# A change to a kernel

A Trainium2 kernel in Tile for eight cores. Each change is traced through the code before it is run; then its result is given, and at the end why.

## The inputs

From the reference program:

~~~python
D_MODEL = 2048
BATCH = 1
SEQ = 512
DEPTH = 1
D_MIX = D_MODEL
D_A = D_MIX // 2
D_B = D_MIX - D_A
N_HEADS_A = 8
HD_A = D_A // N_HEADS_A
N_GROUPS_B = 8
CHUNK = 128
CONV_W = 3
EMB_DIM = 33
N_BANDS = (EMB_DIM - 1) // 2
FILTER_ORDER = 64
DECAY_TARGET = 1e-2
FAST_DECAY_PCT = 0.3
SLOW_DECAY_PCT = 1.5
D_FF = 5504
D_IN = 2 * D_A + 3 * D_B
EPS = 1e-6
kernel_name = "hybrid_sgu_hyena_convglu_encoder"
_first_inputs = setup_float32
_narrow_inputs = setup_float32
~~~

The reference program's inputs, by name, type and shape, before any split over the cores:

~~~text
x: bfloat16 [1, 512, 2048]
norm1_g: bfloat16 [1, 2048]
w_in: bfloat16 [1, 2048, 5120]
sgu_norm_g: bfloat16 [1, 1024]
sgu_w: bfloat16 [1, 8, 128, 128]
sgu_b: bfloat16 [1, 8, 128]
hy_conv_w: bfloat16 [1, 3, 3072]
hy_conv_b: bfloat16 [1, 3072]
hy_f_w1: bfloat16 [1, 33, 64]
hy_f_b1: bfloat16 [1, 64]
hy_f_w2: bfloat16 [1, 64, 64]
hy_f_b2: bfloat16 [1, 64]
hy_f_w3: bfloat16 [1, 64, 64]
hy_f_b3: bfloat16 [1, 64]
hy_f_freq: bfloat16 [1, 64]
hy_f_wout: bfloat16 [1, 64, 2048]
hy_d_skip: bfloat16 [1, 1024]
outnorm_a_g: bfloat16 [1, 1024]
outnorm_b_g: bfloat16 [1, 1024]
w_out: bfloat16 [1, 2048, 2048]
norm2_g: bfloat16 [1, 2048]
ffn_w_up: bfloat16 [1, 2048, 11008]
ffn_dw_w: bfloat16 [1, 3, 5504]
ffn_dw_b: bfloat16 [1, 5504]
ffn_w_down: bfloat16 [1, 5504, 2048]
final_g: bfloat16 [2048]
~~~

## The kernel

This version passes the check below.

~~~python
import math
import numpy as np
import concourse.bass as bass
from concourse import mybir
F32 = mybir.dt.float32
BF = mybir.dt.bfloat16
ALU = mybir.AluOpType
ACT = mybir.ActivationFunctionType
AX = mybir.AxisListType
ALL = ("core_a", "core_b", "hbm")
GROUPS = [list(range(8))]
L = 512
D = 2048
DB = 1024
FF = 688
EPS = 1e-6
SPLIT = 254
def input_shard_spec():
    return {
        "sgu_norm_g": (None, ALL),
        "sgu_w": (None, ALL, None, None),
        "sgu_b": (None, ALL, None),
        "hy_d_skip": (None, ALL),
        "outnorm_a_g": (None, ALL),
        "outnorm_b_g": (None, ALL),
        "w_out": (None, None, ALL),
        "norm2_g": (None, ALL),
        "ffn_dw_w": (None, None, ALL),
        "ffn_dw_b": (None, ALL),
        "ffn_w_down": (None, ALL, None),
        "final_g": (ALL,),
    }
def _tables():
    f32 = np.float32
    t = np.linspace(0.0, 1.0, L, dtype=f32)[:, None]
    w = (f32(2.0 * math.pi / L) * np.arange(L, dtype=f32))[:, None]
    f = np.linspace(1e-4, 15, 16, dtype=f32)[None]
    z = np.concatenate([t, np.cos(f * w), -np.sin(f * w)], axis=-1).astype(f32)
    hi, lo = math.log(1e-2) / 0.3, math.log(1e-2) / 1.5
    deltas = np.abs(np.linspace(lo, hi, DB, dtype=f32))
    win = np.exp(-t * deltas[None]).astype(f32)
    winb = win.copy()
    winb[0] = 0.0
    window = np.stack([win.reshape(L, 8, 128), winb.reshape(L, 8, 128)], axis=2)
    n = np.arange(L, dtype=np.float64) + 0.5
    th = 2.0 * np.pi * np.outer(n, n) / 1024.0
    half = (np.pi * n / 1024.0).reshape(4, 128).T
    rot = np.concatenate([np.cos(half), np.sin(half), -np.sin(half)], axis=1).astype(f32)
    bf = mybir.dt.np(BF) if hasattr(mybir.dt, "np") else None
    if bf is None:
        import ml_dtypes
        bf = ml_dtypes.bfloat16
    return dict(
        zT=np.ascontiguousarray(np.concatenate([z.T, np.ones((1, L), f32)], axis=0)),
        window=window.astype(bf),
        ctab=np.cos(th).astype(bf),
        stab=np.sin(th).astype(bf),
        rot=np.ascontiguousarray(rot),
        ident=np.eye(128).astype(bf),
    )
def kernel(tc, ins, outs):
    from contextlib import ExitStack
    with ExitStack() as st:
        _body(tc, ins, outs, st)
def _body(tc, ins, outs, st):
    nc = tc.nc
    V, S, G, T, SP = nc.vector, nc.scalar, nc.gpsimd, nc.tensor, nc.sync
    tb = {k: nc.inline_tensor(v, name="tb_" + k) for k, v in _tables().items()}
    SYNC = mybir.DependencyInfo(mybir.DependencyClass.Sync, mybir.DependencyReason.DATA)
    keep = st.enter_context(tc.sbuf_pool(name="keep", bufs=1))
    ps = st.enter_context(tc.psum_pool(name="ps", bufs=8))
    def bank(dt=F32):
        return ps.tile([128, 512 if dt == F32 else 1024], dt, name="bank", tag="b")
    def sb(shape, dt, name, **kw):
        return keep.tile(shape, dt, name=name, **kw)
    def after(inst, dep):
        tc.add_manual_dep(inst.ins, dep.ins.name, SYNC, reason="pace")
    YA_t = sb([128, 4160], BF, "YA")
    YB_t = [sb([128, 2048], BF, f"YB{h}") for h in range(2)]
    X2_t = [sb([128, 8, 2, 260], BF, f"X2_{h}") for h in range(2)]
    def r8(ap):
        return ap.rearrange("p (r f) -> p r f", r=8)
    YA = r8(YA_t[:])
    YB = [r8(t[:]) for t in YB_t]
    OD = [r8(YA_t[:, 0:2048]), r8(YA_t[:, 2048:4096]), YB[0]]
    OD3 = [r8(YB_t[1][:, 0:1024]), r8(YB_t[1][:, 1024:2048])]
    FG = [X2_t[i // 2][:, :, i % 2, 0:258] for i in range(4)]
    ZS = sb([128, 8, 4], F32, "ZS")
    YSB = [sb([128, 8, 2], F32, f"YSB{h}") for h in range(2)]
    shared = [YA_t, *YB_t, *X2_t, ZS, *YSB]
    cc = st.enter_context(
        tc.collective(replica_groups=GROUPS, shared_outs=[t[:] for t in shared], sems=20)
    )
    sem_i = iter(cc.sems)
    st.enter_context(tc.manual_schedule())
    def allgather(dst, src):
        sem = next(sem_i)
        inc = cc.remote_dma_broadcast_einops(dst, src, remote_sem=sem, repeat="R p f -> S p R f")
        cc.wait_inc(sem, inc, acquire=[dst])
    def alltoall(dst, src):
        sem = next(sem_i)
        inc = cc.remote_dma_broadcast_einops(dst, src, remote_sem=sem, rearrange="R p S f -> S p R f")
        cc.wait_inc(sem, inc, acquire=[dst])
    x = ins["x"][0]
    xv = x.rearrange("(c p) d -> p c d", p=128)
    wi = ins["w_in"][0].rearrange("(k p) n -> p k n", p=128)
    wu = ins["ffn_w_up"][0].rearrange("(k p) n -> p k n", p=128)
    rowsG = sb([16, 128], BF, "rowsG")
    wf = sb([65, 3, 64], BF, "wf")
    frB = sb([65, 64], BF, "frB")
    zT = sb([34, 512], F32, "zT", tag="zT")
    ident = sb([128, 128], BF, "ident")
    xq = [sb([128, 4, 512], BF, f"xq{q}", tag=f"xq{q}") for q in range(4)]
    SP.dma_start(out=ident[:], in_=tb["ident"][:, :])
    SP.dma_start(out=xq[0][:], in_=xv[:, :, 0:512])
    SP.dma_start(out=rowsG[:], in_=ins["norm1_g"][0].rearrange("(k c) -> k c", c=128))
    SP.dma_start(out=xq[1][:], in_=xv[:, :, 512:1024])
    SP.dma_start(out=zT[:], in_=tb["zT"][:, :])
    SP.dma_start(out=xq[2][:], in_=xv[:, :, 1024:1536])
    wsrc = sb([128, 512], BF, "wsrc")
    V.memset(wsrc[:], 0.5)
    one = sb([128, 1], F32, "one")
    V.memset(one[:], 0.0)
    S.activation(one[:], one[:], ACT.Sin)
    hT = [sb([65, 512], F32, f"mlp_h{i}", tag=f"mlp_h{i}") for i in range(2)]
    for t in hT:
        V.memset(t[64:65, :], 1.0)
    G.dma_start(out=frB[:], in_=ins["hy_f_freq"][0].partition_broadcast(65))
    G.dma_start(out=wf[0:33, 0, :], in_=ins["hy_f_w1"][0])
    G.dma_start(out=wf[33:34, 0, :], in_=ins["hy_f_b1"][:, :])
    G.dma_start(out=wf[0:64, 1, :], in_=ins["hy_f_w2"][0])
    G.dma_start(out=wf[64:65, 1, :], in_=ins["hy_f_b2"][:, :])
    G.dma_start(out=wf[0:64, 2, :], in_=ins["hy_f_w3"][0])
    G.dma_start(out=wf[64:65, 2, :], in_=ins["hy_f_b3"][:, :])
    def warm(n, w=512):
        p = bank()
        for i in range(n):
            T.matmul(p[:, 0:w], lhsT=wsrc[:, 0:128], rhs=wsrc[:, 0:w], start=True, stop=True)
    pid = SP.partition_id()
    w5 = {}
    last = []
    def ld(out, in_, dep=2, extra=None):
        i = SP.dma_start(out=out, in_=in_)
        if dep and len(last) >= dep:
            after(i, last[-dep])
        if extra is not None:
            after(i, extra)
        last.append(i)
        return i
    def load_w(nm, blk, dep=2):
        t = sb([128, 16, 128], BF, "w_" + nm, tag="w_" + nm)
        src = wi[:, :, bass.ds(pid * 128 + blk * 1024, 128)]
        ld(t[:, 0:8, :], src[:, 0:8, :], dep)
        ld(t[:, 8:16, :], src[:, 8:16, :], dep)
        w5[nm] = t
    load_w("av", 1, 0)
    ld(xq[3][:], xv[:, :, 1536:2048], 0)
    load_w("v", 4, 0)
    hw = sb([64, 2, 128], BF, "hw")
    wo_f = ins["hy_f_wout"][0].rearrange("k (s n) -> k s n", s=2)
    ld(hw[:], wo_f[:, :, bass.ds(pid * 128, 128)], 0)
    win = sb([128, 4, 256], BF, "win", tag="win")
    ld(
        win[:],
        tb["window"].rearrange("(a p) r s c -> p a (r s c)", p=128)[:, :, bass.ds(pid * 256, 256)],
        0,
    )
    rowsC = sb([4, 3, 128], BF, "rowsC")
    ld(
        rowsC[0:3, :, :],
        ins["hy_conv_w"][0].rearrange("k (s n) -> k s n", s=3)[:, :, bass.ds(pid * 128, 128)],
        0,
    )
    ld(
        rowsC[3:4, :, :],
        ins["hy_conv_b"].rearrange("k (s n) -> k s n", s=3)[:, :, bass.ds(pid * 128, 128)],
        0,
    )
    load_w("x1", 3, 0)
    ctab = sb([128, 4, 512], BF, "ctab", tag="ctab")
    stab = sb([128, 4, 512], BF, "stab", tag="stab")
    ld(ctab[:], tb["ctab"].rearrange("(a p) f -> p a f", p=128), 3)
    ld(stab[:], tb["stab"].rearrange("(a p) f -> p a f", p=128), 3)
    load_w("au", 0)
    load_w("x0", 2)
    xown = sb([128, 4, 256], BF, "xown")
    ld(xown[:], xv[:, :, bass.ds(pid * 256, 256)])
    wo = sb([128, 16, 256], BF, "wo", tag="wo")
    wo_src = ins["w_out"][0].rearrange("(k p) n -> p k n", p=128)
    ld(wo[:, 0:8, :], wo_src[:, 0:8, :])
    ld(wo[:, 8:16, :], wo_src[:, 8:16, :])
    CUTS = ((0, 256), (256, 512), (512, 688))
    wg = sb([128, 16, FF], BF, "wg")
    def load_wg(i, extra=None):
        a, b = CUTS[i]
        for k in (0, 8):
            ld(wg[:, k : k + 8, a:b], wu[:, k : k + 8, bass.ds(pid * FF + a, b - a)], 2, extra)
    load_wg(0)
    ones_b = sb([128, 128], BF, "ones_b")
    G.memset(ones_b[:], 1.0)
    ones_f = sb([128, 128], F32, "ones_f")
    G.memset(ones_f[:], 1.0)
    mhalf = sb([128, 8], F32, "mhalf")
    G.memset(mhalf[:], -0.5)
    rowsB = sb([6, 128], BF, "rowsB")
    G.dma_start(out=rowsB[0:2, :], in_=ins["norm2_g"][0].rearrange("(k c) -> k c", c=128))
    for i, nm in enumerate(["sgu_norm_g", "hy_d_skip", "outnorm_a_g", "outnorm_b_g"]):
        G.dma_start(out=rowsB[2 + i : 3 + i, :], in_=ins[nm][:, :])
    rowsD = sb([4, FF], BF, "rowsD")
    G.dma_start(out=rowsD[0:3, :], in_=ins["ffn_dw_w"][0])
    G.dma_start(out=rowsD[3:4, :], in_=ins["ffn_dw_b"][:, :])
    sgw = sb([128, 128], BF, "sgw")
    G.dma_start(out=sgw[:], in_=ins["sgu_w"][0, 0])
    sgb = sb([128, 128], BF, "sgb")
    G.dma_start(out=sgb[:], in_=ins["sgu_b"][0, 0].partition_broadcast(128))
    rot = sb([128, 12], F32, "rot")
    G.dma_start(out=rot[:], in_=tb["rot"][:, :])
    gfin = sb([128, 256], BF, "gfin")
    G.dma_start(out=gfin[:], in_=ins["final_g"][:].partition_broadcast(128))
    def rsqrt_cols(src, scale, n, name):
        m = sb([128, n], F32, name + "_m")
        V.tensor_scalar(m[:], src, scale, EPS, ALU.mult, ALU.add)
        r = sb([128, n], F32, name)
        G.tensor_tensor(r[:], m[:], mhalf[:, 0:n], ALU.pow)
        return r
    def stat_cols(src, n, scale, name):
        s = sb([128, n], F32, name + "_t")
        V.tensor_reduce(s[:], src.rearrange("p r c -> p c r"), AX.X, ALU.add)
        return rsqrt_cols(s[:], scale, n, name)
    def spread_diag(cols, n, name):
        dg = sb([128, n, 128], F32, name + "_d", tag="dg")
        for c in range(n):
            V.tensor_scalar(dg[:, c, :], ident[:], cols[:, c : c + 1], None, ALU.mult)
        return dg
    def spread_mm(dg, n, name):
        p = bank()
        for c in range(n):
            T.matmul(p[:, c * 128 : (c + 1) * 128], lhsT=ones_f[:], rhs=dg[:, c, :], start=True, stop=True)
        out = sb([128, n * 128], F32, name)
        S.copy(out[:], p[:, 0 : n * 128])
        return out
    warm(8)
    pA = bank(BF)
    T.transpose(pA[:, 0:16], rowsG[:], ident[0:16, 0:16])
    colA = sb([128, 16], F32, "colA")
    V.tensor_copy(colA[:], pA[:, 0:16])
    xT = sb([128, 16, 512], BF, "xT", tag="xT")
    ssx = sb([128, 4, 4], F32, "ssx")
    def x_in(q):
        for kk in range(4):
            p = bank(BF)
            for c in range(4):
                T.transpose(p[:, c * 128 : (c + 1) * 128], xq[q][:, c, kk * 128 : (kk + 1) * 128], ident[:])
            k = q * 4 + kk
            V.tensor_scalar(xT[:, k, :], p[:, 0:512], colA[:, k : k + 1], None, ALU.mult)
        for c in range(4):
            if c == 3 and q == 3:
                jv = sb([128, 512], BF, "junkv", tag="junkv")
                V.scalar_tensor_tensor(
                    jv[:], xq[q][:, c, :], 1.0, xq[q][:, c, :], ALU.mult, ALU.mult, accum_out=ssx[:, c, q : q + 1]
                )
            else:
                junk = sb([128, 512], BF, "junk", tag="junk")
                S.activation(junk[:], xq[q][:, c, :], ACT.Square, accum_out=ssx[:, c, q : q + 1])
    fw = sb([65, 3, 64], F32, "fw")
    MAGIC = 12582912.0
    h3 = sb([64, 512], BF, "mlp_h2")
    mlp_in = [zT, hT[0], hT[1]]
    mlp_out = [hT[0], hT[1], h3]
    def mlp_prep(i):
        n = 34 if i == 0 else 65
        V.scalar_tensor_tensor(
            fw[0:n, i, :], wf[0:n, i, :], 1.0 / (2.0 * math.pi), frB[0:n, :], ALU.mult, ALU.mult
        )
    def mlp(i):
        n = 34 if i == 0 else 65
        p = bank()
        T.matmul(p[0:64, :], lhsT=fw[0:n, i, :], rhs=mlp_in[i][0:n, :], start=True, stop=True)
        kk = sb([64, 512], F32, "mlp_k", tag="mlp_k")
        V.tensor_scalar(kk[:], p[0:64, :], MAGIC, MAGIC, ALU.add, ALU.subtract)
        u = sb([64, 512], F32, "mlp_u", tag="mlp_u")
        V.tensor_tensor(u[:], p[0:64, :], kk[:], ALU.subtract)
        S.activation(mlp_out[i][0:64, :], u[:], ACT.Sin, scale=2.0 * math.pi * (1.0 - 2e-7))
    pav = [bank() for _ in range(4)]
    def av(q):
        for c in range(4):
            for k in range(4 * q, 4 * q + 4):
                T.matmul(
                    pav[c][:, 0:128],
                    lhsT=xT[:, k, c * 128 : (c + 1) * 128],
                    rhs=w5["av"][:, k, :],
                    start=k == 0,
                    stop=k == 15,
                )
    x_in(0)
    x_in(1)
    warm(2)
    x_in(2)
    mlp_prep(0)
    warm(1)
    mlp(0)
    av(0)
    av(1)
    mlp_prep(1)
    mlp_prep(2)
    x_in(3)
    mlp(1)
    av(2)
    av(3)
    p_v = bank()
    def chan_part(p, nm, ks):
        for k in ks:
            T.matmul(p[:], lhsT=w5[nm][:, k, :], rhs=xT[:, k, :], start=k == 0, stop=k == 15)
    chan_part(p_v, "v", range(0, 4))
    ssx1 = sb([128, 4], F32, "ssx1")
    V.tensor_reduce(ssx1[:], ssx[:], AX.X, ALU.add)
    r1 = rsqrt_cols(ssx1[:], 1.0 / D, 4, "r1")
    mlp(2)
    dg1 = spread_diag(r1, 4, "R1")
    chan_part(p_v, "v", range(4, 10))
    R1 = spread_mm(dg1, 4, "R1")
    pB = bank(BF)
    T.transpose(pB[:, 0:6], rowsB[:], ident[0:6, 0:6])
    for s in range(3):
        T.transpose(pB[:, 8 + 4 * s : 12 + 4 * s], rowsC[:, s, :], ident[0:4, 0:4])
    for i in range(6):
        w = 128 if i < 5 else 48
        T.transpose(pB[0:w, 24 + 4 * i : 28 + 4 * i], rowsD[:, i * 128 : i * 128 + w], ident[0:4, 0:4])
    T.transpose(pB[:, 128:256], sgw[:], ident[:])
    colB = sb([128, 48], F32, "colB")
    V.tensor_copy(colB[:, 0:6], pB[:, 0:6])
    V.tensor_copy(colB[:, 8:20], pB[:, 8:20])
    V.tensor_copy(colB[:, 24:44], pB[:, 24:44])
    V.tensor_copy(colB[0:48, 44:48], pB[0:48, 44:48])
    sgT = sb([128, 128], BF, "sgT")
    V.tensor_copy(sgT[:], pB[:, 128:256])
    g2c, sgn_g, dsk, oga, ogb = colB[:, 0:2], colB[:, 2:3], colB[:, 3:4], colB[:, 4:5], colB[:, 5:6]
    def cw(s, k):
        return colB[:, 8 + 4 * s + k : 9 + 4 * s + k]
    def dw(i, k, w=128):
        return colB[0:w, 24 + 4 * i + k : 25 + 4 * i + k]
    chan_part(p_v, "v", range(10, 16))
    gv = sb([128, 4, 128], F32, "gv", tag="gv")
    zss = sb([128, 4], F32, "zss")
    for c in range(4):
        S.activation(gv[:, c, :], pav[c][:, 0:128], ACT.Gelu, scale=r1[:, c : c + 1])
    for c in range(4):
        j2 = sb([128, 128], F32, "j2", tag="j2")
        S.activation(j2[:], gv[:, c, :], ACT.Square, accum_out=zss[:, c : c + 1])
    allgather(ZS[:], zss[:])
    hfb = sb([128, 4, 256], F32, "hfb", tag="xq0")
    hab = sb([128, 4, 256], BF, "hab", tag="hab")
    AB = sb([128, 4, 256], BF, "AB", tag="AB")
    def conv_ops(s, pre, o, t0, t1, slot):
        a = sb([128, 512], F32, "cva", tag=slot)
        V.tensor_scalar(a[:, t0:t1], pre[:, 1 + t0 : 1 + t1], cw(s, 1), cw(s, 3), ALU.mult, ALU.add)
        V.scalar_tensor_tensor(a[:, t0:t1], pre[:, t0:t1], cw(s, 0), a[:, t0:t1], ALU.mult, ALU.add)
        V.scalar_tensor_tensor(o[:, t0:t1], pre[:, 2 + t0 : 2 + t1], cw(s, 2), a[:, t0:t1], ALU.mult, ALU.add)
    def pre_tile(nm):
        pre = sb([128, 514], BF, "pre_" + nm, tag="pre_" + nm)
        V.memset(pre[:, 0:1], 0.0)
        V.memset(pre[:, 513:514], 0.0)
        return pre
    pre_v, pre_x1, pre_x0 = pre_tile("v"), pre_tile("x1"), pre_tile("x0")
    bv = sb([128, 512], BF, "bv")
    bx1 = sb([128, 512], BF, "bx1")
    bx0 = sb([128, 512], F32, "bx0")
    for c in range(4):
        p = bank()
        T.matmul(
            p[:, 0:256],
            lhsT=h3[:, c * 128 : (c + 1) * 128],
            rhs=hw[:].rearrange("k s n -> k (s n)"),
            start=True,
            stop=True,
        )
        V.tensor_tensor(hfb[:, c, :], p[:, 0:256], win[:, c, :], ALU.mult)
        S.activation(hab[:, c, :], hfb[:, c, :], ACT.Abs)
    G.tensor_tensor(AB[:, :, 0:128], hfb[:, :, 0:128], hfb[:, :, 128:256], ALU.add)
    G.tensor_tensor(AB[:, :, 128:256], hfb[:, :, 0:128], hfb[:, :, 128:256], ALU.subtract)
    V.tensor_tensor(pre_v[:, 1:513], p_v[:], R1[:], ALU.mult)
    conv_ops(2, pre_v, bv, 0, 512, "cva0")
    p_x1 = bank()
    chan_part(p_x1, "x1", range(16))
    V.tensor_tensor(pre_x1[:, 1:513], p_x1[:], R1[:], ALU.mult)
    conv_ops(1, pre_x1, bx1, 0, 512, "cva1")
    u = sb([128, 512], BF, "u", tag="u")
    V.tensor_tensor(u[:], bv[:], bx1[:], ALU.mult)
    pl = bank()
    for c in range(4):
        for s in range(2):
            T.matmul(
                pl[:, 0:1],
                lhsT=hab[:, c, s * 128 : (s + 1) * 128],
                rhs=ones_b[:, 0:1],
                start=c == 0 and s == 0,
                stop=c == 3 and s == 1,
            )
    il1 = sb([128, 1], F32, "il1")
    KCS = sb([128, 4, 2, 128], F32, "KCS", tag="xq3")
    KSC = sb([128, 4, 2, 128], F32, "KSC", tag="xq1")
    def kspec(f):
        p = bank()
        for j, tab in enumerate((ctab, stab)):
            for c in range(4):
                T.matmul(
                    p[:, j * 256 : (j + 1) * 256],
                    lhsT=tab[:, c, f * 128 : (f + 1) * 128],
                    rhs=AB[:, c, :],
                    start=c == 0,
                    stop=c == 3,
                )
        cs, sn, nsn = rot[:, f : f + 1], rot[:, 4 + f : 5 + f], rot[:, 8 + f : 9 + f]
        tk = sb([128, 2, 128], F32, "tk", tag=f"tk{f % 2}")
        S.activation(tk[:, 0, :], p[:, 0:128], ACT.Copy, scale=cs)
        S.activation(tk[:, 1, :], p[:, 128:256], ACT.Copy, scale=nsn)
        V.scalar_tensor_tensor(KCS[:, f, 0, :], p[:, 256:384], sn, tk[:, 0, :], ALU.mult, ALU.add)
        V.scalar_tensor_tensor(KCS[:, f, 1, :], p[:, 384:512], cs, tk[:, 1, :], ALU.mult, ALU.add)
        G.tensor_copy(KSC[:, f, 0, :], KCS[:, f, 1, :])
        G.tensor_copy(KSC[:, f, 1, :], KCS[:, f, 0, :])
    for f in range(2):
        kspec(f)
    zs1 = sb([128, 4], F32, "zs1")
    V.tensor_reduce(zs1[:], ZS[:].rearrange("p r c -> p c r"), AX.X, ALU.add)
    rv = rsqrt_cols(zs1[:], 1.0 / DB, 4, "rv")
    zv = sb([128, 4, 128], BF, "zv", tag="zv")
    V.tensor_tensor(zv[:], gv[:], rv[:].unsqueeze(2).broadcast_to([128, 4, 128]), ALU.mult)
    kspec(2)
    pu = bank(BF)
    for c in range(4):
        T.transpose(pu[:, c * 128 : (c + 1) * 128], u[:, c * 128 : (c + 1) * 128], ident[:])
    un = sb([128, 4, 128], BF, "un", tag="un")
    S.copy(un[:], pu[:, 0:512])
    kspec(3)
    V.tensor_scalar(il1[:], pl[:, 0:1], EPS, 512.0, ALU.add, ALU.mult)
    V.reciprocal(il1[:], il1[:])
    ud = sb([128, 512], F32, "ud", tag="ud")
    G.tensor_scalar(ud[:], u[:], dsk, None, ALU.mult)
    p_au = bank()
    chan_part(p_au, "au", range(12))
    psg = bank()
    for c in range(4):
        T.matmul(psg[:, c * 128 : (c + 1) * 128], lhsT=zv[:, c, :], rhs=sgT[:], start=True, stop=True)
    chan_part(p_au, "au", range(12, 16))
    sp_ = sb([128, 512], F32, "sp_", tag="mlp_h1")
    V.scalar_tensor_tensor(
        sp_[:].rearrange("p (c i) -> p c i", c=4),
        psg[:].rearrange("p (c i) -> p c i", c=4),
        sgn_g,
        sgb[:].unsqueeze(1).broadcast_to([128, 4, 128]),
        ALU.mult,
        ALU.add,
    )
    tu = sb([128, 512], F32, "tu", tag="mlp_u")
    V.tensor_tensor(tu[:], p_au[:], R1[:], ALU.mult)
    zu = sb([128, 512], F32, "zu", tag="mlp_h0")
    S.activation(zu[:], tu[:], ACT.Gelu)
    ya = sb([128, 512], F32, "ya", tag="zT")
    V.tensor_tensor(ya[:], sp_[:], zu[:], ALU.mult)
    yas = sb([128, 520], BF, "yas", tag="yas")
    sqa = sb([128, 512], BF, "sqa", tag="sqa")
    S.activation(sqa[:], ya[:], ACT.Square)
    S.activation(yas[:, 0:512], ya[:], ACT.Copy, scale=oga)
    pf = []
    for g in range(2):
        p = bank()
        q = bank()
        for ff in range(2):
            f = 2 * g + ff
            for j, tab in enumerate((ctab, stab)):
                for c in range(4):
                    T.matmul(
                        p[:, (2 * ff + j) * 128 : (2 * ff + j + 1) * 128],
                        lhsT=tab[:, c, f * 128 : (f + 1) * 128],
                        rhs=un[:, c, :],
                        start=c == 0,
                        stop=c == 3,
                    )
        pf.append(p)
        if g == 0:
            psa = q
    p_x0 = bank()
    def x0_part(ks, a, b):
        for k in ks:
            T.matmul(p_x0[:, a:b], lhsT=w5["x0"][:, k, :], rhs=xT[:, k, a:b], start=k == 0, stop=k == 15)
    x0_part(range(8), 0, 258)
    for c in range(4):
        T.matmul(psa[:, c : c + 1], lhsT=sqa[:, c * 128 : (c + 1) * 128], rhs=ones_b[:, 0:1], start=True, stop=True)
    S.copy(yas[:, 512:520].bitcast(F32), psa[:, 0:4])
    allgather(r8(YA_t[:].bitcast(F32)), yas[:].bitcast(F32))
    x0_part(range(8, 16), 0, 258)
    p_x0b = bank()
    for k in range(16):
        T.matmul(p_x0b[:, 0:254], lhsT=w5["x0"][:, k, :], rhs=xT[:, k, 258:512], start=k == 0, stop=k == 15)
    YC = sb([128, 4, 128], BF, "YC")
    YS = sb([128, 4, 128], BF, "YS")
    prod = sb([128, 2, 2, 2, 128], F32, "prod", tag="xq2")
    for g in range(2):
        v2 = pf[g][:].rearrange("p (f j c) -> p f j c", f=2, j=2)
        V.tensor_tensor(prod[:, 0], v2, KCS[:, 2 * g : 2 * g + 2], ALU.mult)
        V.tensor_tensor(prod[:, 1], v2, KSC[:, 2 * g : 2 * g + 2], ALU.mult)
        V.tensor_tensor(YC[:, 2 * g : 2 * g + 2, :], prod[:, 0, :, 0, :], prod[:, 0, :, 1, :], ALU.subtract)
        V.tensor_tensor(YS[:, 2 * g : 2 * g + 2, :], prod[:, 1, :, 0, :], prod[:, 1, :, 1, :], ALU.add)
    pst = bank()
    def stat_b(h):
        for c in range(2):
            T.matmul(
                pst[:, 2 * h + c : 2 * h + c + 1],
                lhsT=sqb[h][:, c * 128 : (c + 1) * 128],
                rhs=ones_b[:, 0:1],
                start=True,
                stop=True,
            )
        s = sb([128, 2], F32, f"sb_ss{h}")
        S.copy(s[:], pst[:, 2 * h : 2 * h + 2])
        allgather(YSB[h][:], s[:])
    def pa_mm(c):
        p = bank()
        for k in range(8):
            T.matmul(p[:, 0:256], lhsT=YA[:, k, c * 128 : (c + 1) * 128], rhs=wo[:, k, :], start=k == 0, stop=k == 7)
        return p
    def conv_b(t0, t1, slot):
        a = sb([128, 512], F32, "cva", tag=slot)
        S.activation(a[:, t0:t1], pre_x0[:, 1 + t0 : 1 + t1], ACT.Identity, scale=cw(0, 1), bias=cw(0, 3))
        V.scalar_tensor_tensor(a[:, t0:t1], pre_x0[:, t0:t1], cw(0, 0), a[:, t0:t1], ALU.mult, ALU.add)
        V.scalar_tensor_tensor(bx0[:, t0:t1], pre_x0[:, 2 + t0 : 2 + t1], cw(0, 2), a[:, t0:t1], ALU.mult, ALU.add)
    pinv = [bank(), bank()]
    yb = sb([128, 512], F32, "yb", tag="mlp_u")
    tyb = sb([128, 512], F32, "tyb", tag="mlp_k")
    sqb = [sb([128, 256], BF, f"sqb{h}") for h in range(2)]
    V.tensor_tensor(pre_x0[:, 1:259], p_x0[:, 0:258], R1[:, 0:258], ALU.mult)
    conv_b(0, 256, "cva0")
    V.tensor_tensor(pre_x0[:, 259:513], p_x0b[:, 0:254], R1[:, 258:512], ALU.mult)
    cvb = sb([128, 512], F32, "cva", tag="cva1")
    S.activation(cvb[:, 256:512], pre_x0[:, 257:513], ACT.Identity, scale=cw(0, 1), bias=cw(0, 3))
    pa = []
    for h in range(2):
        sl = slice(h * 256, (h + 1) * 256)
        i = 0
        for f in range(4):
            for lhs, tab in ((YC, ctab), (YS, stab)):
                T.matmul(pinv[h][:, 0:256], lhsT=lhs[:, f, :], rhs=tab[:, f, sl], start=i == 0, stop=i == 7)
                i += 1
        if h == 1:
            pa.append(pa_mm(0))
            stat_b(0)
            pa.append(pa_mm(1))
            pa.append(pa_mm(2))
            V.scalar_tensor_tensor(
                cvb[:, 256:512], pre_x0[:, 256:512], cw(0, 0), cvb[:, 256:512], ALU.mult, ALU.add
            )
            ra = stat_cols(YA[:, :, 512:520].bitcast(F32), 4, 1.0 / DB, "ra")
            V.scalar_tensor_tensor(
                bx0[:, 256:512], pre_x0[:, 258:514], cw(0, 2), cvb[:, 256:512], ALU.mult, ALU.add
            )
        V.scalar_tensor_tensor(tyb[:, sl], pinv[h][:, 0:256], il1[:], ud[:, sl], ALU.mult, ALU.add)
        V.tensor_tensor(yb[:, sl], tyb[:, sl], bx0[:, sl], ALU.mult)
        S.activation(sqb[h][:], yb[:, sl], ACT.Square)
        ybs = sb([128, 256], BF, f"ybs{h}")
        V.tensor_scalar(ybs[:], yb[:, sl], ogb, None, ALU.mult)
        allgather(YB[h], ybs[:])
    stat_b(1)
    x2f = sb([128, 4, 256], F32, "x2f")
    xa = sb([128, 4, 256], F32, "xa")
    def pa_ev(c, p):
        V.scalar_tensor_tensor(xa[:, c, :], p[:, 0:256], ra[:, c : c + 1], xown[:, c, :], ALU.mult, ALU.add)
    R2 = []
    xs = [sb([128, 258], BF, f"xs{c}") for c in range(4)]
    first_pb = []
    rb = [None, None]
    pb = {}
    def pb_mm(c, ks):
        h, c2 = c // 2, c % 2
        if c not in pb:
            pb[c] = bank()
        for k in ks:
            i = T.matmul(
                pb[c][:, 0:256],
                lhsT=YB[h][:, k, c2 * 128 : (c2 + 1) * 128],
                rhs=wo[:, 8 + k, :],
                start=k == 0,
                stop=k == 7,
            )
            if k == 0 and c2 == 0:
                first_pb.append(i)
    xb_t = {}
    def pb_xb(c):
        h, c2 = c // 2, c % 2
        xb = sb([128, 256], BF, "xb", tag=f"xb{c2}")
        V.scalar_tensor_tensor(xb[:], pb[c][:, 0:256], rb[h][:, c2 : c2 + 1], xa[:, c, :], ALU.mult, ALU.add)
        xb_t[c] = xb
    def pb_t(c):
        h, c2 = c // 2, c % 2
        xb = xb_t[c]
        pt = bank(BF)
        for j in range(2):
            T.transpose(pt[:, j * 128 : (j + 1) * 128], xb[:, j * 128 : (j + 1) * 128], ident[:])
        jx = sb([128, 256], BF, "jx", tag="jx")
        S.activation(jx[:], xb[:], ACT.Square, accum_out=xs[c][:, 256:258].bitcast(F32))
        V.tensor_scalar(xs[c][:, 0:128], pt[:, 0:128], g2c[:, 0:1], None, ALU.mult)
        V.tensor_scalar(xs[c][:, 128:256], pt[:, 128:256], g2c[:, 1:2], None, ALU.mult)
        allgather(X2_t[h][:, :, c2, 0:258].bitcast(F32), xs[c][:].bitcast(F32))
    def x2_keep(c):
        h, c2 = c // 2, c % 2
        V.scalar_tensor_tensor(
            x2f[:, c, :], pb[c][:, 0:256], rb[h][:, c2 : c2 + 1], xa[:, c, :], ALU.mult, ALU.add
        )
    for c in (0, 1):
        pa_ev(c, pa[c])
    rb[0] = stat_cols(YSB[0][:], 2, 1.0 / DB, "rb0")
    pb_mm(0, range(8))
    pb_xb(0)
    pb_mm(1, range(4))
    pb_t(0)
    pb_mm(1, range(4, 8))
    pb_xb(1)
    pa.append(pa_mm(3))
    pb_t(1)
    pa_ev(2, pa[2])
    pa_ev(3, pa[3])
    rb[1] = stat_cols(YSB[1][:], 2, 1.0 / DB, "rb1")
    pb_mm(2, range(8))
    pb_xb(2)
    pb_mm(3, range(8))
    pb_xb(3)
    load_wg(1)
    load_wg(2)
    WVT = ("av", "v", "x1", "au", "x0")
    wvt = [sb([128, 3, FF], BF, f"wv{i}", tag="w_" + WVT[i]) for i in range(5)]
    wvl = sb([128, 1, FF], BF, "wvl", tag="win")
    def load_wv(i, extra):
        ld(wvt[i][:], wu[:, 3 * i : 3 * i + 3, bass.ds(pid * FF + 5504, FF)], 2, extra)
    def wv(k, cols):
        return wvt[k // 3][:, k % 3, cols] if k < 15 else wvl[:, 0, cols]
    gh = sb([128, 12, 514], BF, "gh", tag="xT")
    gpre, hid = gh[:, 0:6, :], gh[:, 6:12, 0:512]
    G.memset(gh[:, 0:6, 0:1], 0.0)
    G.memset(gh[:, 0:6, 513:514], 0.0)
    wr = sb([128, 16, 112], BF, "wr")
    r2 = [None, None]
    R2 = [None, None]
    def r2_prep(h):
        r2[h] = stat_cols(
            X2_t[h][:, :, :, 256:258].bitcast(F32).rearrange("p r c o -> p r (c o)"), 2, 1.0 / D, f"r2_{h}"
        )
        return spread_diag(r2[h], 2, f"R2_{h}")
    first_up = []
    def up(h, wf, cols, m):
        p = bank()
        for k in range(16):
            r, j = k // 2, k % 2
            T.matmul(
                p[0:m, 0:256].rearrange("p (c t) -> p c t", c=2),
                lhsT=wf(k, cols),
                rhs=X2_t[h][:, r, :, j * 128 : (j + 1) * 128],
                start=k == 0,
                stop=k == 15,
            )
        return p
    def up_half(p, c2, wf, cols):
        for k in range(16):
            r, j = k // 2, k % 2
            i = T.matmul(
                p[:, c2 * 128 : (c2 + 1) * 128],
                lhsT=wf(k, cols),
                rhs=X2_t[0][:, r, c2, j * 128 : (j + 1) * 128],
                start=k == 0,
                stop=k == 15,
            )
            if not first_up:
                first_up.append(i)
    def wgf(k, cols):
        return wg[:, k, cols]
    def wrf(k, cols):
        return wr[:, k, cols]
    def g_conv(i, t0, t1):
        w = 128 if i < 5 else 48
        n = t1 - t0
        ca = sb([128, 258], F32, "ca", tag=("pre_v", "pre_x1")[i % 2])
        S.activation(ca[0:w, 0:n], gpre[0:w, i, t0 + 1 : t1 + 1], ACT.Copy, scale=dw(i, 1, w))
        V.scalar_tensor_tensor(ca[0:w, 0:n], gpre[0:w, i, t0:t1], dw(i, 0, w), ca[0:w, 0:n], ALU.mult, ALU.add)
        V.scalar_tensor_tensor(
            ca[0:w, 0:n], gpre[0:w, i, t0 + 2 : t1 + 2], dw(i, 2, w), ca[0:w, 0:n], ALU.mult, ALU.add
        )
        S.activation(hid[0:w, i, t0:t1], ca[0:w, 0:n], ACT.Gelu, bias=dw(i, 3, w))
    def g_post(h, i, p):
        V.tensor_tensor(gpre[:, i, 1 + h * 256 : 257 + h * 256], p[:, 0:256], R2[h][:, :], ALU.mult)
        g_conv(i, *((0, SPLIT) if h == 0 else (SPLIT, 512)))
    def gt(h, i):
        return up(h, wgf, slice(i * 128, (i + 1) * 128), 128)
    def up_both(wf_, cols, m):
        p = bank()
        for h in range(2):
            for k in range(16):
                r, j = k // 2, k % 2
                T.matmul(
                    p[0:m, h * 256 : (h + 1) * 256].rearrange("p (c t) -> p c t", c=2),
                    lhsT=wf_(k, cols),
                    rhs=X2_t[h][:, r, :, j * 128 : (j + 1) * 128],
                    start=k == 0,
                    stop=k == 15,
                )
        return p
    def vt(i):
        p = up_both(wv, slice(i * 128, (i + 1) * 128), 128)
        V.tensor_tensor(hid[:, i, :], p[:], hid[:, i, :], ALU.mult)
    g0, g1 = bank(), bank()
    up_half(g0, 0, wgf, slice(0, 128))
    pb_t(2)
    up_half(g1, 0, wgf, slice(128, 256))
    pb_t(3)
    dgA = r2_prep(0)
    up_half(g0, 1, wgf, slice(0, 128))
    up_half(g1, 1, wgf, slice(128, 256))
    R2[0] = spread_mm(dgA, 2, "R2_0")
    for i in range(5):
        load_wv(i, first_up[0])
    ld(wvl[:], wu[:, 15:16, bass.ds(pid * FF + 5504, FF)], 2)
    wd = []
    for i, tg in enumerate(("ctab", "stab", "xq0", "xq1", "xq2", "xq3")):
        t = sb([128, D], BF, f"wd{i}", tag=tg)
        w = 128 if i < 5 else 48
        ld(t[0:w, :], ins["ffn_w_down"][0, i * 128 : i * 128 + w, :], 2)
        wd.append(t)
    x2_keep(0)
    x2_keep(1)
    g_post(0, 0, g0)
    g_post(0, 1, g1)
    x2_keep(2)
    x2_keep(3)
    g2 = gt(0, 2)
    dgB = r2_prep(1)
    g_post(0, 2, g2)
    g_post(0, 3, gt(0, 3))
    g4 = gt(0, 4)
    R2[1] = spread_mm(dgB, 2, "R2_1")
    g_post(0, 4, g4)
    for i in range(5):
        g_post(1, i, gt(1, i))
    G.memset(wr[:, :, 48:64], 0.0)
    G.tensor_copy(wr[:, :, 0:48], wg[:, :, 640:688])
    for i in range(5):
        G.tensor_copy(wr[:, 3 * i : 3 * i + 3, 64:112], wvt[i][:, :, 640:688])
    G.tensor_copy(wr[:, 15:16, 64:112], wvl[:, :, 640:688])
    for i in range(3):
        vt(i)
    pr = up_both(wrf, slice(0, 112), 112)
    for h in range(2):
        sl = slice(h * 256, (h + 1) * 256)
        V.tensor_tensor(gpre[0:48, 5, 1 + h * 256 : 257 + h * 256], pr[0:48, sl], R2[h][0:48, :], ALU.mult)
    g_conv(5, 0, 256)
    g_conv(5, 256, 512)
    V.tensor_tensor(hid[0:48, 5, :], pr[64:112, :], hid[0:48, 5, :], ALU.mult)
    for i in (3, 4):
        vt(i)
    os_all = sb([128, 2, 8, 256], BF, "os", tag="wo")
    os_t = [os_all[:, i] for i in range(2)]
    KORD = (0, 1, 2, 5, 3, 4)
    def down_mm(c):
        pd = [bank() for _ in range(4)]
        for i in KORD:
            w = 128 if i < 5 else 48
            for n in range(4):
                T.matmul(
                    pd[n][:],
                    lhsT=hid[0:w, i, c * 128 : (c + 1) * 128],
                    rhs=wd[i][0:w, n * 512 : (n + 1) * 512],
                    start=i == KORD[0],
                    stop=i == KORD[-1],
                )
        return pd
    def down_out(c, pd):
        os_ = os_t[c % 2]
        for n in range(4):
            dst = os_[:, 2 * n : 2 * n + 2, :].rearrange("p a b -> p (a b)")
            if n % 2 == 0:
                S.copy(dst, pd[n][:])
            else:
                V.tensor_copy(dst, pd[n][:])
        alltoall(OD[c], os_)
    def down_half(s):
        pd = [bank() for _ in range(2)]
        for i in KORD:
            w = 128 if i < 5 else 48
            wr_ = wd[i][0:w, :].rearrange("p (r s c) -> p r s c", r=8, s=2)
            for n in range(2):
                T.matmul(
                    pd[n][:].rearrange("p (r c) -> p r c", r=4),
                    lhsT=hid[0:w, i, 384:512],
                    rhs=wr_[:, 4 * n : 4 * n + 4, s, :],
                    start=i == KORD[0],
                    stop=i == KORD[-1],
                )
        return pd
    def half_out(s, pd):
        os_ = sb([128, 8, 128], BF, f"os3{s}", tag=("w_x1", "w_au")[s])
        o = os_[:].rearrange("p r c -> p (r c)")
        S.copy(o[:, 0:512], pd[0][:])
        V.tensor_copy(o[:, 512:1024], pd[1][:])
        alltoall(OD3[s], os_[:])
    def fin_tail(c, src):
        x3 = sb([128, 256], F32, "x3", tag=("pre_x0", "yas")[c % 2])
        V.scalar_tensor_tensor(x3[:], src, r2[c // 2][:, c % 2 : c % 2 + 1], x2f[:, c, :], ALU.mult, ALU.add)
        fs = sb([128, 258], BF, "fs", tag=f"fs{c % 2}")
        jf = sb([128, 256], BF, "jx", tag="jx")
        S.activation(jf[:], x3[:], ACT.Square, accum_out=fs[:, 256:258].bitcast(F32))
        V.tensor_tensor(fs[:, 0:256], x3[:], gfin[:], ALU.mult)
        allgather(FG[c].bitcast(F32), fs[:].bitcast(F32))
    def fin_sum_v(c):
        sv = sb([128, 256], F32, "sv", tag="ud")
        V.tensor_reduce(sv[:], OD[c].rearrange("p r f -> p f r"), AX.X, ALU.add)
        fin_tail(c, sv[:])
    x33 = sb([128, 256], F32, "x33", tag="pre_x0")
    fs3 = sb([128, 260], BF, "fs3", tag="yas")
    def half_fin(s):
        sl = slice(s * 128, (s + 1) * 128)
        p = bank()
        for r in range(8):
            T.matmul(p[:, 0:128], lhsT=ident[:], rhs=OD3[s][:, r, :], start=r == 0, stop=r == 7)
        V.scalar_tensor_tensor(x33[:, sl], p[:, 0:128], r2[1][:, 1:2], x2f[:, 3, sl], ALU.mult, ALU.add)
        jf = sb([128, 256], BF, "jx", tag="jx")
        S.activation(jf[:, 0:128], x33[:, sl], ACT.Square, accum_out=fs3[:, 256 + 2 * s : 258 + 2 * s].bitcast(F32))
        V.tensor_tensor(fs3[:, sl], x33[:, sl], gfin[:, sl], ALU.mult)
        dst = X2_t[1][:, :, 1, :]
        if s == 0:
            allgather(dst[:, :, 0:128], fs3[:, 0:128])
        else:
            allgather(dst[:, :, 128:260].bitcast(F32), fs3[:, 128:260].bitcast(F32))
    ot_t = [sb([128, 8, 256], BF, f"ot{i}", tag="w_" + WVT[i]) for i in range(2)]
    def fin_out(c):
        ot = ot_t[c % 2]
        fg = X2_t[c // 2][:, :, c % 2, :]
        s3 = sb([128, 1], F32, f"s3_{c}")
        if c < 3:
            V.tensor_reduce(s3[:], fg[:, :, 256:258].bitcast(F32).rearrange("p r c -> p c r"), AX.X, ALU.add)
        else:
            V.tensor_reduce(s3[:], fg[:, :, 256:260].bitcast(F32), AX.XY, ALU.add)
        r3 = rsqrt_cols(s3[:], 1.0 / D, 1, f"r3_{c}")
        o = outs[0][0, c * 128 : (c + 1) * 128, :]
        if c < 3:
            V.tensor_scalar(ot[:, 0:5, :], fg[:, 0:5, 0:256], r3[:], None, ALU.mult)
            S.activation(ot[:, 5:8, :], fg[:, 5:8, 0:256], ACT.Copy, scale=r3[:])
            SP.dma_start(out=o, in_=ot[:].rearrange("p a b -> p (a b)"))
        else:
            V.tensor_scalar(ot[:, 0:3, :], fg[:, 0:3, 0:256], r3[:], None, ALU.mult)
            S.activation(ot[:, 5:8, :], fg[:, 5:8, 0:256], ACT.Copy, scale=r3[:])
            SP.dma_start(out=o[:, 0:768], in_=ot[:, 0:3, :].rearrange("p a b -> p (a b)"))
            V.tensor_scalar(ot[:, 3:5, :], fg[:, 3:5, 0:256], r3[:], None, ALU.mult)
            SP.dma_start(out=o[:, 768:2048], in_=ot[:, 3:8, :].rearrange("p a b -> p (a b)"))
    pd = down_mm(0)
    down_out(0, pd)
    pd = down_mm(1)
    fin_sum_v(0)
    down_out(1, pd)
    pd = down_mm(2)
    fin_out(0)
    fin_sum_v(1)
    down_out(2, pd)
    pd = down_half(0)
    half_out(0, pd)
    pd = down_half(1)
    fin_out(1)
    fin_sum_v(2)
    half_out(1, pd)
    half_fin(0)
    half_fin(1)
    fin_out(2)
    fin_out(3)
~~~

## The check

Each version is built for the chip and then run in the instruction-level simulator with its race detector on. The run must end, and the outputs must be finite and agree with the reference within bounds. A version can fail by a data race, a semaphore race, a deadlock, NaN or inf, wrong values, a read of memory that it has not written, or a refusal by the build. The simulator fills memory that was never written with NaN and refuses most reads of bytes that still belong to an earlier tile. Tile gives a tile its slot at its first write; tiles of one tag take their slots in the order in which the code first writes them, while other ready work may be reordered; a deadlock over slots is found when the kernel is built. The race detector takes semaphore waits and drains, with what follows from them, as order. Queue order serves between TensorE's matmuls and transposes, except in the row-tile case below; on another engine it does not order a compute instruction's write after an earlier compute instruction's read, whatever the distance. It also counts as data races, when nothing orders them, two engines on one PSUM bank and 32-partition quadrant, reads included; two matmuls from different row tiles of one tiling mode into one bank and quadrant; and two Pool instructions in which different Q7 cores both read or both write the same 16 partitions, the cores being counted from each operand's start partition. A wait on an engine's compute instruction covers its earlier compute instructions. Most reads of SBUF or PSUM bytes last written under another tensor's name are refused, padding included.

## Change 1, to the kernel above

~~~diff
--- before.py
+++ after.py
@@ -44,8 +44,7 @@
     window = np.stack([win.reshape(L, 8, 128), winb.reshape(L, 8, 128)], axis=2)
     n = np.arange(L, dtype=np.float64) + 0.5
     th = 2.0 * np.pi * np.outer(n, n) / 1024.0
-    half = (np.pi * n / 1024.0).reshape(4, 128).T
-    rot = np.concatenate([np.cos(half), np.sin(half), -np.sin(half)], axis=1).astype(f32)
+    ph = 2.0 * np.pi * np.outer(np.arange(L, dtype=np.float64), n) / 1024.0
     bf = mybir.dt.np(BF) if hasattr(mybir.dt, "np") else None
     if bf is None:
         import ml_dtypes
@@ -55,7 +54,7 @@
         window=window.astype(bf),
         ctab=np.cos(th).astype(bf),
         stab=np.sin(th).astype(bf),
-        rot=np.ascontiguousarray(rot),
+        ktab=np.stack([np.cos(ph), np.sin(ph)]).astype(bf),
         ident=np.eye(128).astype(bf),
     )
 def kernel(tc, ins, outs):
@@ -177,6 +176,9 @@
         0,
     )
     load_w("x1", 3, 0)
+    ktab = sb([128, 2, 4, 512], BF, "ktab", tag="wo")
+    for j in range(2):
+        ld(ktab[:, j], tb["ktab"][j].rearrange("(a p) f -> p a f", p=128), 3)
     ctab = sb([128, 4, 512], BF, "ctab", tag="ctab")
     stab = sb([128, 4, 512], BF, "stab", tag="stab")
     ld(ctab[:], tb["ctab"].rearrange("(a p) f -> p a f", p=128), 3)
@@ -185,17 +187,13 @@
     load_w("x0", 2)
     xown = sb([128, 4, 256], BF, "xown")
     ld(xown[:], xv[:, :, bass.ds(pid * 256, 256)])
-    wo = sb([128, 16, 256], BF, "wo", tag="wo")
     wo_src = ins["w_out"][0].rearrange("(k p) n -> p k n", p=128)
-    ld(wo[:, 0:8, :], wo_src[:, 0:8, :])
-    ld(wo[:, 8:16, :], wo_src[:, 8:16, :])
     CUTS = ((0, 256), (256, 512), (512, 688))
     wg = sb([128, 16, FF], BF, "wg")
     def load_wg(i, extra=None):
         a, b = CUTS[i]
         for k in (0, 8):
             ld(wg[:, k : k + 8, a:b], wu[:, k : k + 8, bass.ds(pid * FF + a, b - a)], 2, extra)
-    load_wg(0)
     ones_b = sb([128, 128], BF, "ones_b")
     G.memset(ones_b[:], 1.0)
     ones_f = sb([128, 128], F32, "ones_f")
@@ -213,8 +211,6 @@
     G.dma_start(out=sgw[:], in_=ins["sgu_w"][0, 0])
     sgb = sb([128, 128], BF, "sgb")
     G.dma_start(out=sgb[:], in_=ins["sgu_b"][0, 0].partition_broadcast(128))
-    rot = sb([128, 12], F32, "rot")
-    G.dma_start(out=rot[:], in_=tb["rot"][:, :])
     gfin = sb([128, 256], BF, "gfin")
     G.dma_start(out=gfin[:], in_=ins["final_g"][:].partition_broadcast(128))
     def rsqrt_cols(src, scale, n, name):
@@ -295,10 +291,10 @@
     x_in(0)
     x_in(1)
     warm(2)
+    mlp_prep(0)
     x_in(2)
-    mlp_prep(0)
-    warm(1)
     mlp(0)
+    warm(2)
     av(0)
     av(1)
     mlp_prep(1)
@@ -399,45 +395,48 @@
     il1 = sb([128, 1], F32, "il1")
     KCS = sb([128, 4, 2, 128], F32, "KCS", tag="xq3")
     KSC = sb([128, 4, 2, 128], F32, "KSC", tag="xq1")
-    def kspec(f):
-        p = bank()
-        for j, tab in enumerate((ctab, stab)):
-            for c in range(4):
-                T.matmul(
-                    p[:, j * 256 : (j + 1) * 256],
-                    lhsT=tab[:, c, f * 128 : (f + 1) * 128],
-                    rhs=AB[:, c, :],
-                    start=c == 0,
-                    stop=c == 3,
-                )
-        cs, sn, nsn = rot[:, f : f + 1], rot[:, 4 + f : 5 + f], rot[:, 8 + f : 9 + f]
-        tk = sb([128, 2, 128], F32, "tk", tag=f"tk{f % 2}")
-        S.activation(tk[:, 0, :], p[:, 0:128], ACT.Copy, scale=cs)
-        S.activation(tk[:, 1, :], p[:, 128:256], ACT.Copy, scale=nsn)
-        V.scalar_tensor_tensor(KCS[:, f, 0, :], p[:, 256:384], sn, tk[:, 0, :], ALU.mult, ALU.add)
-        V.scalar_tensor_tensor(KCS[:, f, 1, :], p[:, 384:512], cs, tk[:, 1, :], ALU.mult, ALU.add)
-        G.tensor_copy(KSC[:, f, 0, :], KCS[:, f, 1, :])
-        G.tensor_copy(KSC[:, f, 1, :], KCS[:, f, 0, :])
-    for f in range(2):
-        kspec(f)
+    def kspec(g):
+        p = bank()
+        for ff in range(2):
+            f = 2 * g + ff
+            for j in range(2):
+                for c in range(4):
+                    T.matmul(
+                        p[:, (2 * ff + j) * 128 : (2 * ff + j + 1) * 128],
+                        lhsT=ktab[:, j, c, f * 128 : (f + 1) * 128],
+                        rhs=AB[:, c, j * 128 : (j + 1) * 128],
+                        start=c == 0,
+                        stop=c == 3,
+                    )
+        k = KCS[:, 2 * g : 2 * g + 2]
+        S.copy(k.rearrange("p f j c -> p (f j c)"), p[:])
+        G.tensor_copy(KSC[:, 2 * g : 2 * g + 2, 0, :], k[:, :, 1, :])
+        G.tensor_copy(KSC[:, 2 * g : 2 * g + 2, 1, :], k[:, :, 0, :])
+    kspec(0)
+    kspec(1)
+    wo = sb([128, 16, 256], BF, "wo", tag="wo")
+    load_wg(0)
+    load_wg(1)
+    ld(wo[:, 0:8, :], wo_src[:, 0:8, :])
+    ld(wo[:, 8:16, :], wo_src[:, 8:16, :])
+    load_wg(2)
     zs1 = sb([128, 4], F32, "zs1")
     V.tensor_reduce(zs1[:], ZS[:].rearrange("p r c -> p c r"), AX.X, ALU.add)
     rv = rsqrt_cols(zs1[:], 1.0 / DB, 4, "rv")
     zv = sb([128, 4, 128], BF, "zv", tag="zv")
     V.tensor_tensor(zv[:], gv[:], rv[:].unsqueeze(2).broadcast_to([128, 4, 128]), ALU.mult)
-    kspec(2)
+    p_au = bank()
+    chan_part(p_au, "au", range(4))
     pu = bank(BF)
     for c in range(4):
         T.transpose(pu[:, c * 128 : (c + 1) * 128], u[:, c * 128 : (c + 1) * 128], ident[:])
     un = sb([128, 4, 128], BF, "un", tag="un")
     S.copy(un[:], pu[:, 0:512])
-    kspec(3)
     V.tensor_scalar(il1[:], pl[:, 0:1], EPS, 512.0, ALU.add, ALU.mult)
     V.reciprocal(il1[:], il1[:])
     ud = sb([128, 512], F32, "ud", tag="ud")
     G.tensor_scalar(ud[:], u[:], dsk, None, ALU.mult)
-    p_au = bank()
-    chan_part(p_au, "au", range(12))
+    chan_part(p_au, "au", range(4, 12))
     psg = bank()
     for c in range(4):
         T.matmul(psg[:, c * 128 : (c + 1) * 128], lhsT=zv[:, c, :], rhs=sgT[:], start=True, stop=True)
@@ -623,8 +622,6 @@
     pb_xb(2)
     pb_mm(3, range(8))
     pb_xb(3)
-    load_wg(1)
-    load_wg(2)
     WVT = ("av", "v", "x1", "au", "x0")
     wvt = [sb([128, 3, FF], BF, f"wv{i}", tag="w_" + WVT[i]) for i in range(5)]
     wvl = sb([128, 1, FF], BF, "wvl", tag="win")
@@ -772,11 +769,7 @@
     def down_out(c, pd):
         os_ = os_t[c % 2]
         for n in range(4):
-            dst = os_[:, 2 * n : 2 * n + 2, :].rearrange("p a b -> p (a b)")
-            if n % 2 == 0:
-                S.copy(dst, pd[n][:])
-            else:
-                V.tensor_copy(dst, pd[n][:])
+            S.copy(os_[:, 2 * n : 2 * n + 2, :].rearrange("p a b -> p (a b)"), pd[n][:])
         alltoall(OD[c], os_)
     def down_half(s):
         pd = [bank() for _ in range(2)]
@@ -810,13 +803,16 @@
         sv = sb([128, 256], F32, "sv", tag="ud")
         V.tensor_reduce(sv[:], OD[c].rearrange("p r f -> p f r"), AX.X, ALU.add)
         fin_tail(c, sv[:])
+    def sum_mm(src, n):
+        p = bank()
+        for r in range(8):
+            T.matmul(p[:, 0:n], lhsT=ident[:], rhs=src[:, r, :], start=r == 0, stop=r == 7)
+        return p
     x33 = sb([128, 256], F32, "x33", tag="pre_x0")
     fs3 = sb([128, 260], BF, "fs3", tag="yas")
     def half_fin(s):
         sl = slice(s * 128, (s + 1) * 128)
-        p = bank()
-        for r in range(8):
-            T.matmul(p[:, 0:128], lhsT=ident[:], rhs=OD3[s][:, r, :], start=r == 0, stop=r == 7)
+        p = sum_mm(OD3[s], 128)
         V.scalar_tensor_tensor(x33[:, sl], p[:, 0:128], r2[1][:, 1:2], x2f[:, 3, sl], ALU.mult, ALU.add)
         jf = sb([128, 256], BF, "jx", tag="jx")
         S.activation(jf[:, 0:128], x33[:, sl], ACT.Square, accum_out=fs3[:, 256 + 2 * s : 258 + 2 * s].bitcast(F32))
@@ -827,15 +823,19 @@
         else:
             allgather(dst[:, :, 128:260].bitcast(F32), fs3[:, 128:260].bitcast(F32))
     ot_t = [sb([128, 8, 256], BF, f"ot{i}", tag="w_" + WVT[i]) for i in range(2)]
-    def fin_out(c):
-        ot = ot_t[c % 2]
+    r3s = {}
+    def fin_stat(c):
         fg = X2_t[c // 2][:, :, c % 2, :]
         s3 = sb([128, 1], F32, f"s3_{c}")
         if c < 3:
             V.tensor_reduce(s3[:], fg[:, :, 256:258].bitcast(F32).rearrange("p r c -> p c r"), AX.X, ALU.add)
         else:
             V.tensor_reduce(s3[:], fg[:, :, 256:260].bitcast(F32), AX.XY, ALU.add)
-        r3 = rsqrt_cols(s3[:], 1.0 / D, 1, f"r3_{c}")
+        r3s[c] = rsqrt_cols(s3[:], 1.0 / D, 1, f"r3_{c}")
+    def fin_out(c):
+        ot = ot_t[c % 2]
+        fg = X2_t[c // 2][:, :, c % 2, :]
+        r3 = r3s[c]
         o = outs[0][0, c * 128 : (c + 1) * 128, :]
         if c < 3:
             V.tensor_scalar(ot[:, 0:5, :], fg[:, 0:5, 0:256], r3[:], None, ALU.mult)
@@ -847,22 +847,27 @@
             SP.dma_start(out=o[:, 0:768], in_=ot[:, 0:3, :].rearrange("p a b -> p (a b)"))
             V.tensor_scalar(ot[:, 3:5, :], fg[:, 3:5, 0:256], r3[:], None, ALU.mult)
             SP.dma_start(out=o[:, 768:2048], in_=ot[:, 3:8, :].rearrange("p a b -> p (a b)"))
-    pd = down_mm(0)
-    down_out(0, pd)
-    pd = down_mm(1)
+    pd0 = down_mm(0)
+    down_out(0, pd0)
+    pd1 = down_mm(1)
     fin_sum_v(0)
-    down_out(1, pd)
-    pd = down_mm(2)
+    down_out(1, pd1)
+    pd2 = down_mm(2)
+    fin_stat(0)
     fin_out(0)
     fin_sum_v(1)
-    down_out(2, pd)
-    pd = down_half(0)
-    half_out(0, pd)
-    pd = down_half(1)
+    down_out(2, pd2)
+    pd3 = down_half(0)
+    half_out(0, pd3)
+    pd4 = down_half(1)
+    p2 = sum_mm(OD[2], 256)
+    fin_stat(1)
+    half_out(1, pd4)
+    fin_tail(2, p2[:, 0:256])
     fin_out(1)
-    fin_sum_v(2)
-    half_out(1, pd)
     half_fin(0)
     half_fin(1)
+    fin_stat(2)
     fin_out(2)
+    fin_stat(3)
     fin_out(3)
~~~

### Trace

1. The diff, hunk by hunk.
   - `_tables`: `half`/`rot` go; `ph` and `ktab` [2,512,512] bf16 come.
   - Loads: `ktab` [128,2,4,512] BF takes tag `wo`, with two loads; the early `wo` and `load_wg(0)` go; the `rot` tile goes.
   - Prologue: `mlp_prep(0)` moves before `x_in(2)`; `warm(1)` becomes `warm(2)` after `mlp(0)`.
   - `kspec(g)`: one bank, 16 matmuls, one ScalarE copy, two Pool copies; `tk0`/`tk1` go.
   - After it: `wo` and `wg` loads; `p_au` opens before `pu`.
   - Late `load_wg(1)`, `load_wg(2)` go.
   - `down_out`: four ScalarE copies. `sum_mm` is factored out; `fin_stat` splits from `fin_out`; the tail is reordered and chunk 2 is summed on TensorE.

2. Is the new spectrum the same function? The old code had th = 2π(n+.5)(m+.5)/1024 and half = π(m+.5)/1024. `KCS[:, f, 0, :]` was stab·A·sin(half) + ctab·A·cos(half) = ΣA·cos(th−half). `KCS[:, f, 1, :]` was stab·B·cos(half) − ctab·B·sin(half) = ΣB·sin(th−half). Now th−half = 2πn(m+.5)/1024, which is `np.outer(np.arange(L), n)` with n already carrying 0.5. Rows are time and columns frequency. The load `"(a p) f -> p a f"` puts time on partitions, as `win` and hence `AB` have it, and lhsT columns are frequencies. j=0 uses `AB[:, c, 0:128]` (A) with cosine, j=1 uses B with sine. The identity is exact; rounding moves to one bf16 table where two were used.

3. Layout and accumulation in `kspec`. For g=0: ff=0,j=0 fills columns 0:128, j=1 128:256, ff=1 256:384 and 384:512, exactly one 512-fp32 bank. `c` is innermost, so each four-matmul group closes before the next `start`. The Trainium skill's PSUM page says that start clears bits of the whole bank, not data; closed groups keep their sums. g=1 writes f=2,3. `KCS[:, 2:4]` has f stride 256, j stride 128, so `(f j c)` merges to one run of 512. Only ScalarE reads the bank. Pool reads `k` from SBUF, legally, and fills KSC halves 0 and 1 for both f, all starting at partition 0. Every KCS and KSC element is written before `prod`.

4. Tag `wo`, one slot: ktab 2·4·512·2 = 8192 bytes, wo 16·256·2 = 8192, os 2·8·256·2 = 8192. First writes in code order are ktab, wo, os. Could the SP queue stall for ever at `ld(wo[:, 0:8, :], ...)`? It needs the end of `kspec(1)` matmuls. Those need AB (Pool), `hab`/`hfb` inputs, `hw`, `win` and the ktab loads, all issued on SP earlier. The x1 and v weights that TensorE uses before kspec are also earlier, as are au, x0, ctab, stab. Nothing kspec needs is behind the stalled load, so no cycle. Both halves of `wo` are written before `pa_mm` reads; both j of ktab are loaded before use.

5. `wg` loads: calls (0), (1), (2) cover columns 0:256, 256:512, 512:688, each in k halves, before any `up`. The tile has no earlier tenant. `ld` with dep 2 names only earlier loads in `last`. Removing the late calls leaves no column unloaded. Space falls by rot and the two tk slots; ktab sits in an existing slot.

6. Prologue. `mlp_prep(0)` waits on Pool-issued DMAs of `wf` and `frB`, which depend on nothing in `x_in(2)`. `warm(2)` takes a fresh bank that is never read. `mlp(0)` still writes hT[0] before `mlp_prep(1)` and `mlp(1)`.

7. Bank order around kspec, first writes: pl, k0, k1, p_au, pu, psg, pf0, pf1, then p_x0, psa, p_x0b. Ninth, p_x0 needs one of these eight banks released: k0 and k1 are freed by ScalarE copies, and pl by `V.tensor_scalar(il1[:], pl[:, 0:1], ...)`. V reaches that after `zv`, which waits for ZS sent well before by every core. psa, p_x0b and pinv[0] need further released banks, and pl, k0, k1, pu, psg and p_au are all freed by instructions printed before them. The unwritten second `q` takes no slot. `p_au` runs k 0:4, 4:12, 12:16 with start at 0 and stop at 15, alone in its bank. No circular wait.

8. `down_out` loses VectorE copies. Did the send then lose order over V's older reads of shared buffers? The OD[0] send follows copies of `pd0`, whose matmuls wait for `hid` written last by V in `vt`; V's `r2_prep` reads precede that. V's `ra` read of YA precedes the xs writes sent into X2, without which no peer can reach OD[0]. YB[0], the target of OD[2], is read by TensorE before the later X2 transposes. FG[0] overwrites X2 only after OD[0] has arrived from all peers. The order survives through TensorE and ScalarE.

9. Tail. `p2 = sum_mm(OD[2], 256)`: identity times eight blocks gives [128,256] in fp32, start r=0, stop r=7. OD[2] arrives through `alltoall` with `acquire=[dst]` before it is read. A peer's OD[2] needs its `fin_out(0)` and `fin_sum_v(1)`, hence FG[0] and OD[1], all sent earlier by every core; nothing waits on a later half. `fin_stat(1)` before `half_out(1)` needs FG[1], sent in `fin_sum_v(1)`. Banks: pd0 four, pd1 four, pd2 reuses pd0's, pd3 and pd4 pd1's, p2 and the half sums pd2's, freed by ScalarE. `fin_tail(2, p2[:, 0:256])` has one PSUM input on V, legal by the skill's PSUM page.

10. Tags there: pre_x0 goes x3(0), x3(2), x33; yas goes x3(1), fs3; first writes keep that order. `r3s[c]` is set before each `fin_out(c)`: 0, 1, 2, 3. Sends count ZS 1, YA 1, YB 2, YSB 2, X2 4, alltoall 5, FG 3, half_fin 2 = 20, equal to `sems=20`.

11. Weighing: no fault met. The riskiest new access is the `wo` load into ktab's slot, closed by the `kspec(1)` matmuls, which depend only on earlier SP work. Next is TensorE's read of OD[2], closed by the alltoall's acquire. The forecast is a pass, with some doubt left for the bounds and unseen collective queues.

Verdict before the run: it passes the check (chance of passing: 86 in 100).

### Result

The version passed the check.

## Why change 1 passed

A near version read memory that it had not written, or went out of bounds:

~~~text
concourse.bass_interp.WorkerFailure: Worker process crashed during simulation: 1 (exit code 1), 2 (exit code 1), 5 (exit code 1), 7 (exit code 1)
Worker 1 raised RuntimeError: Attempt to read data for sbuf tensor wo_627 (id: 103) accessed memory that's potentially conflicting with
- ktab_163 (line 74, id: 33)
(The other workers' errors are in this exception's `raised`, and on stderr.)
~~~

From that version to this one:

~~~diff
--- before.py
+++ after.py
@@ -416,4 +416,9 @@
     kspec(1)
     wo = sb([128, 16, 256], BF, "wo", tag="wo")
+    load_wg(0)
+    load_wg(1)
+    ld(wo[:, 0:8, :], wo_src[:, 0:8, :])
+    ld(wo[:, 8:16, :], wo_src[:, 8:16, :])
+    load_wg(2)
     zs1 = sb([128, 4], F32, "zs1")
     V.tensor_reduce(zs1[:], ZS[:].rearrange("p r c -> p c r"), AX.X, ALU.add)
@@ -618,9 +623,4 @@
     pb_mm(3, range(8))
     pb_xb(3)
-    load_wg(0)
-    load_wg(1)
-    ld(wo[:, 0:8, :], wo_src[:, 0:8, :])
-    ld(wo[:, 8:16, :], wo_src[:, 8:16, :])
-    load_wg(2)
     WVT = ("av", "v", "x1", "au", "x0")
     wvt = [sb([128, 3, FF], BF, f"wv{i}", tag="w_" + WVT[i]) for i in range(5)]
~~~

The riskiest spot is the one `wo` slot, now lent first to `ktab` (8192 bytes a partition, as `wo`). `ktab` is read only in `kspec(0)` and `kspec(1)`. `wo` is first read by TensorE in `pa_mm`, at `rhs=wo[:, k, :]`. The two `ld(wo[...])` lines stand between them in the code, after `kspec(1)` and ahead of `pa_mm(0)`, and cover k 0:8 and 8:16. So `wo`'s first write takes the slot only after `ktab`'s last reads, and every read of `wo` depends on a load printed before it.

The near version kept the tile call `wo = sb(...)` after `kspec(1)` but put the loads after `pb_xb(3)`. By then `pa_mm(0)` to `pa_mm(3)` and the `pb_mm` calls had been emitted, so they read `wo` with no write before them. The message names exactly this pair: `wo_627` conflicting with `ktab_163`. The deciding rule comes from the check and the message: a tile takes its slot at its first write, not at the tile() call, and most reads of bytes last written under another name are refused, as here the matmul's read of `wo`.

In the kernel before the change the two loads of `wo` stood in the prologue and the slot had no earlier tenant. The wait of the SP queue at `ld(wo[:, 0:8, :], ...)` cannot close a cycle: what `kspec(1)` needs was loaded earlier on that queue or, like `wf` and `frB`, by DMAs that Pool issues in the prologue and that do not wait for this load.

The trace in hindsight. The forecast was right, and step 4 decided it: ktab, wo, os as tenants of one slot, "Both halves of `wo` are written before `pa_mm` reads", and no load that `kspec` needs queued behind the stalled one. The near version breaks precisely that quoted condition.

The recount agrees: 8192 bytes for each of the three tenants, 20 sends against `sems=20`, and the bank order in steps 7 and 9. Steps 4 and 11 overstate one point: `kspec(1)` does not rest on earlier SP work alone, since `AB` is computed by Pool from `hfb`, which needs `h3` and so `wf` and `frB`, and Pool issues those two loads, as step 6 says. The conclusion stands, because those loads are in the prologue and wait for nothing behind the stalled one. The pass settles for the simulator the doubts left in step 11 about the bounds and the collective queues. The build and race detector also accepted the reordered tail of steps 8 and 9. No run on a chip was made.

To carry over. When a change lends a tile's slot to an earlier tenant and moves the loads of the later tile, check that the loads stand before the later tile's first read in the code, and that nothing the tenant's last reads need is queued behind them; the position of the tile() call does not secure the first.
